# Final layer norm moved from PE/PSUM and bn_stats to ScalarE accumulators and two VectorE passes

A Trainium2 kernel in raw Bass, reviewed for correctness before it was run.

## The reference

~~~python
import jax, jax.numpy as jnp
from jax import lax
import numpy as np
D_MODEL = 1024
BATCH = 1
SEQ = 1024
DEPTH = 1
ML_WIDTH = D_MODEL // 2
ML_HEADS = 4
ML_HEAD_DIM = ML_WIDTH // ML_HEADS
ML_CHUNK = 128
G_WIDTH = D_MODEL // 4
G_HEADS = 4
G_HEAD_DIM = G_WIDTH // G_HEADS
G_CHUNK = 128
C_WIDTH = D_MODEL // 4
C_GROUPS = 4
CONV_WIDTH = 31
MIX_WIDTH = ML_WIDTH + G_WIDTH + C_WIDTH
P_IN = 4 * ML_WIDTH + 2 * ML_HEADS + 2 * G_WIDTH + 2 * C_WIDTH
N_EXPERTS = 16
N_GROUPS = 4
EXPERTS_PER_GROUP = N_EXPERTS // N_GROUPS
TOP_K = 2
D_EXPERT = D_MODEL // 2
DEEPNORM_ALPHA = (2.0 * DEPTH) ** 0.25
DEEPNORM_BETA = (8.0 * DEPTH) ** -0.25
LN_EPS = 1e-5
kernel_name = "hybrid_mlstm_gmlp_conv_groupmoe_deepnorm"
def layer_norm(x, w, b, eps=LN_EPS):
    xf = x.astype(jnp.float32)
    mu = xf.mean(-1, keepdims=True)
    var = jnp.square(xf - mu).mean(-1, keepdims=True)
    return ((xf - mu) * lax.rsqrt(var + eps) * w.astype(jnp.float32) + b.astype(jnp.float32)).astype(x.dtype)
def mlstm_chunkwise(q, k, v, i_pre, f_pre):
    B_, S_, H_, Dh = q.shape
    L = ML_CHUNK
    NC = S_ // L
    f32 = jnp.float32
    def chunks(t):
        return t.astype(f32).reshape(B_, NC, L, H_, -1).transpose(0, 3, 1, 2, 4)
    q_c = chunks(q)
    k_c = chunks(k) * (Dh ** -0.5)
    v_c = chunks(v)
    logi = i_pre.astype(f32).reshape(B_, NC, L, H_).transpose(0, 3, 1, 2)
    logf = jax.nn.log_sigmoid(f_pre.astype(f32)).reshape(B_, NC, L, H_).transpose(0, 3, 1, 2)
    b = jnp.cumsum(logf, axis=-1)
    g = b[..., -1]
    a = g[..., None] - b + logi
    def step(carry, xs):
        C, n, m = carry
        k_j, v_j, a_j, g_j = xs
        m_new = jnp.maximum(g_j + m, a_j.max(-1))
        w = jnp.exp(a_j - m_new[..., None])
        decay = jnp.exp(g_j + m - m_new)
        C_new = decay[..., None, None] * C + jnp.einsum('bhl,bhld,bhle->bhde', w, k_j, v_j)
        n_new = decay[..., None] * n + jnp.einsum('bhl,bhld->bhd', w, k_j)
        return (C_new, n_new, m_new), (C, n, m)
    init = (jnp.zeros((B_, H_, Dh, Dh), f32), jnp.zeros((B_, H_, Dh), f32), jnp.zeros((B_, H_), f32))
    xs = (jnp.moveaxis(k_c, 2, 0), jnp.moveaxis(v_c, 2, 0), jnp.moveaxis(a, 2, 0), jnp.moveaxis(g, 2, 0))
    _, (C_prev, n_prev, m_prev) = lax.scan(step, init, xs)
    C_prev = jnp.moveaxis(C_prev, 0, 2)
    n_prev = jnp.moveaxis(n_prev, 0, 2)
    m_prev = jnp.moveaxis(m_prev, 0, 2)
    causal = jnp.tril(jnp.ones((L, L), bool))
    log_d = jnp.where(causal, b[..., :, None] - b[..., None, :] + logi[..., None, :], -jnp.inf)
    log_inter = b + m_prev[..., None]
    m_row = jnp.maximum(log_inter, log_d.max(-1))
    p = jnp.einsum('bhcld,bhcsd->bhcls', q_c, k_c) * jnp.exp(log_d - m_row[..., None])
    w_inter = jnp.exp(log_inter - m_row)
    num = jnp.einsum('bhcls,bhcsd->bhcld', p, v_c) + w_inter[..., None] * jnp.einsum('bhcld,bhcde->bhcle', q_c, C_prev)
    den = p.sum(-1) + w_inter * jnp.einsum('bhcld,bhcd->bhcl', q_c, n_prev)
    h = num / jnp.maximum(jnp.abs(den), jnp.exp(-m_row))[..., None]
    return h.transpose(0, 2, 3, 1, 4).reshape(B_, S_, H_ * Dh)
def mixer(x, w_in, b_in, mlstm_norm_w, gmlp_norm_w, gmlp_norm_b, gmlp_ws, gmlp_bs,
          conv_w, conv_b, conv_norm_w, conv_norm_b, w_out):
    B_, S_, _ = x.shape
    proj = x @ w_in + b_in
    sizes = (ML_WIDTH,) * 4 + (ML_HEADS,) * 2 + (G_WIDTH,) * 2 + (C_WIDTH,) * 2
    q, k, v, o, i_pre, f_pre, gu, gv, ca, cb = jnp.split(proj, np.cumsum(sizes)[:-1].tolist(), axis=-1)
    heads = lambda t: t.reshape(B_, S_, ML_HEADS, ML_HEAD_DIM)
    h = mlstm_chunkwise(heads(q), heads(k), heads(v), i_pre, f_pre)
    hh = h.reshape(B_, S_, ML_HEADS, ML_HEAD_DIM)
    mu = hh.mean(-1, keepdims=True)
    var = jnp.square(hh - mu).mean(-1, keepdims=True)
    hh = ((hh - mu) * lax.rsqrt(var + 1e-6)).reshape(B_, S_, ML_WIDTH) * mlstm_norm_w.astype(jnp.float32)
    h_a = (jax.nn.sigmoid(o.astype(jnp.float32)) * hh).astype(x.dtype)
    u = jax.nn.gelu(gu)
    z = layer_norm(jax.nn.gelu(gv), gmlp_norm_w, gmlp_norm_b)
    z = z.reshape(B_, S_ // G_CHUNK, G_CHUNK, G_HEADS, G_HEAD_DIM)
    ws = gmlp_ws * jnp.tril(jnp.ones((G_CHUNK, G_CHUNK), gmlp_ws.dtype))
    z = jnp.einsum('hts,bcshd->bcthd', ws, z) + gmlp_bs.T[:, :, None]
    h_b = u * z.reshape(B_, S_, G_WIDTH)
    c = ca * jax.nn.sigmoid(cb)
    c = lax.conv_general_dilated(c, conv_w[:, None, :], window_strides=(1,),
                                 padding=[(CONV_WIDTH - 1, 0)],
                                 dimension_numbers=('NWC', 'WIO', 'NWC'),
                                 feature_group_count=C_WIDTH) + conv_b
    h_c = jax.nn.silu(layer_norm(c, conv_norm_w, conv_norm_b))
    return jnp.concatenate([h_a, h_b, h_c], axis=-1) @ w_out
def moe(x, router_w, router_b, w_gate, w_up, w_down):
    B_, S_, D_ = x.shape
    xt = x.reshape(B_ * S_, D_)
    s = jax.nn.sigmoid(xt.astype(jnp.float32) @ router_w.astype(jnp.float32))
    sel = s + router_b.astype(jnp.float32)
    gscore = lax.top_k(sel.reshape(-1, N_GROUPS, EXPERTS_PER_GROUP), 2)[0].sum(-1)
    gidx = jnp.argmax(gscore, axis=-1)
    in_group = (jnp.arange(N_EXPERTS) // EXPERTS_PER_GROUP)[None, :] == gidx[:, None]
    _, eidx = lax.top_k(jnp.where(in_group, sel, -jnp.inf), TOP_K)
    gate = jnp.take_along_axis(s, eidx, axis=1)
    gate = gate / gate.sum(-1, keepdims=True)
    combine = (jax.nn.one_hot(eidx, N_EXPERTS, dtype=jnp.float32) * gate[..., None]).sum(1).astype(x.dtype)
    out = jnp.zeros_like(xt)
    for e in range(N_EXPERTS):
        hid = jax.nn.silu(xt @ w_gate[e]) * (xt @ w_up[e])
        out = out + combine[:, e:e + 1] * (hid @ w_down[e])
    return out.reshape(B_, S_, D_)
def setup_inputs(seed: int = 0) -> dict:
    key = jax.random.key(seed)
    ks = jax.random.split(key, 24)
    f32 = jnp.float32
    nrm = lambda k, shape, scale: jax.random.normal(k, shape, f32) * scale
    L = DEPTH
    x = nrm(ks[0], (BATCH, SEQ, D_MODEL), 1.0)
    v_lo = 2 * ML_WIDTH
    w_in = nrm(ks[1], (L, D_MODEL, P_IN), D_MODEL ** -0.5)
    w_in = w_in.at[:, :, v_lo:v_lo + ML_WIDTH].multiply(DEEPNORM_BETA)
    f_lo = 4 * ML_WIDTH + ML_HEADS
    b_in = nrm(ks[2], (L, P_IN), 0.02).at[:, f_lo:f_lo + ML_HEADS].add(jnp.linspace(3.0, 6.0, ML_HEADS))
    mlstm_norm_w = 1.0 + nrm(ks[3], (L, ML_WIDTH), 0.02)
    gmlp_norm_w = 1.0 + nrm(ks[4], (L, G_WIDTH), 0.02)
    gmlp_norm_b = nrm(ks[5], (L, G_WIDTH), 0.02)
    gmlp_ws = nrm(ks[6], (L, G_HEADS, G_CHUNK, G_CHUNK), G_CHUNK ** -0.5)
    gmlp_bs = 1.0 + nrm(ks[7], (L, G_HEADS, G_CHUNK), 0.02)
    conv_w = nrm(ks[8], (L, CONV_WIDTH, C_WIDTH), CONV_WIDTH ** -0.5)
    conv_b = nrm(ks[9], (L, C_WIDTH), 0.02)
    conv_norm_w = 1.0 + nrm(ks[10], (L, C_WIDTH), 0.02)
    conv_norm_b = nrm(ks[11], (L, C_WIDTH), 0.02)
    w_out = nrm(ks[12], (L, MIX_WIDTH, D_MODEL), MIX_WIDTH ** -0.5 * DEEPNORM_BETA)
    ln1_w = 1.0 + nrm(ks[13], (L, D_MODEL), 0.02)
    ln1_b = nrm(ks[14], (L, D_MODEL), 0.02)
    router_w = nrm(ks[15], (D_MODEL, N_EXPERTS), D_MODEL ** -0.5)
    router_b = nrm(ks[16], (N_EXPERTS,), 0.01)
    w_gate = nrm(ks[17], (L, N_EXPERTS, D_MODEL, D_EXPERT), D_MODEL ** -0.5)
    w_up = nrm(ks[18], (L, N_EXPERTS, D_MODEL, D_EXPERT), D_MODEL ** -0.5)
    w_down = nrm(ks[19], (L, N_EXPERTS, D_EXPERT, D_MODEL), D_EXPERT ** -0.5 * DEEPNORM_BETA)
    ln2_w = 1.0 + nrm(ks[20], (L, D_MODEL), 0.02)
    ln2_b = nrm(ks[21], (L, D_MODEL), 0.02)
    return {"x": x, "w_in": w_in, "b_in": b_in, "mlstm_norm_w": mlstm_norm_w,
            "gmlp_norm_w": gmlp_norm_w, "gmlp_norm_b": gmlp_norm_b, "gmlp_ws": gmlp_ws, "gmlp_bs": gmlp_bs,
            "conv_w": conv_w, "conv_b": conv_b, "conv_norm_w": conv_norm_w, "conv_norm_b": conv_norm_b,
            "w_out": w_out, "ln1_w": ln1_w, "ln1_b": ln1_b, "router_w": router_w, "router_b": router_b,
            "w_gate": w_gate, "w_up": w_up, "w_down": w_down, "ln2_w": ln2_w, "ln2_b": ln2_b}
def reference(x, w_in, b_in, mlstm_norm_w, gmlp_norm_w, gmlp_norm_b, gmlp_ws, gmlp_bs,
              conv_w, conv_b, conv_norm_w, conv_norm_b, w_out, ln1_w, ln1_b, router_w, router_b,
              w_gate, w_up, w_down, ln2_w, ln2_b):
    for l in range(DEPTH):
        y = mixer(x, w_in[l], b_in[l], mlstm_norm_w[l], gmlp_norm_w[l], gmlp_norm_b[l], gmlp_ws[l], gmlp_bs[l],
                  conv_w[l], conv_b[l], conv_norm_w[l], conv_norm_b[l], w_out[l])
        x = layer_norm(DEEPNORM_ALPHA * x + y, ln1_w[l], ln1_b[l])
        y = moe(x, router_w, router_b, w_gate[l], w_up[l], w_down[l])
        x = layer_norm(DEEPNORM_ALPHA * x + y, ln2_w[l], ln2_b[l])
    return x
_drawn_inputs = setup_inputs
def setup_inputs(seed=0):
    import zlib
    import numpy as np
    out = dict(_drawn_inputs(seed))
    spreads = {}
    factors = {'mlstm_norm_w': 4.084,
     'gmlp_norm_w': 8.0,
     'gmlp_norm_b': 5.277,
     'gmlp_bs': 8.0,
     'conv_b': 2.928,
     'conv_norm_w': 4.363,
     'conv_norm_b': 4.345,
     'ln2_w': 2.952,
     'ln2_b': 2.749}
    for name, (base, spread) in spreads.items():
        noise = np.random.default_rng([zlib.crc32(name.encode()), seed]).standard_normal(out[name].shape)
        drawn = base * np.exp(spread * noise) if base else spread * noise
        out[name] = __import__('jax').numpy.asarray(drawn.astype(out[name].dtype))
    for name, factor in factors.items():
        out[name] = (out[name] * factor).astype(out[name].dtype)
    return out
~~~

## The kernel before

This version passed the check below.

Parts that the change does not touch are left out, as marked.

~~~python
from contextlib import ExitStack
import concourse.bass as bass
import numpy as np
from concourse import mybir
F32 = mybir.dt.float32
F32R = mybir.dt.float32r
I32 = mybir.dt.int32
BF16 = mybir.dt.bfloat16
ALU = mybir.AluOpType
AF = mybir.ActivationFunctionType
AX = mybir.AxisListType
P = 128
D = 1024
SEQ = 1024
KC = D // P
T = SEQ // P
HEADS = 4
DH = 128
MLW = HEADS * DH
GW = 256
GHD = GW // HEADS
CW = 256
TAPS = 31
NE = 16
NG = 4
EG = NE // NG
DE = 512
FC = DE // P
ALPHA = 2.0 ** 0.25
LN_EPS = 1e-5
ML_EPS = 1e-6
KSCALE = DH ** -0.5
NEG = -1.0e30
TILES_MAX = (2 * SEQ + NE * (P - 1)) // P
SMALL = 1160
UNITS = 12
C_Q, C_K, C_V, C_O, C_GATE = 0, MLW, 2 * MLW, 3 * MLW, 4 * MLW
C_GU = C_GATE + 2 * HEADS
C_GV = C_GU + GW
C_CA = C_GV + GW
GROUPS = [(C_GATE, 2 * HEADS + GW), (C_GV, GW), (C_CA, 2 * CW), (C_Q, MLW), (C_K, MLW), (C_V, MLW), (C_O, MLW)]
JOBS = 8
DH2 = DE // 2
PASSES = ((0, 0), (1, 0), (0, 1))
PRIMED = 1
ADDED = 32
class Chunk:
    def __init__(self, c, n, r):
        self.c, self.n, self.r, self.b = c, n, r, n % 2
    def plus(self, d):
        n = self.n + d
        return Chunk(self.c + d, n, self.r + (n // 2 - self.n // 2))
def chunk_steps(eng, step, own=None):
    def settled(c, n, r):
        if own:
# ... lines 56 to 68 left out
class Links:
    def __init__(self, eng, sem, name):
# ... lines 71 to 73 left out
        self.base = 0
    def done(self, ins):
        self.n += 1
        ins.then_inc(self.sem, 1)
        return self.base + self.n
    def link(self, ins):
        self.eng.wait_ge(self.sem, self.done(ins))
    def settle(self):
        if self.n:
# ... lines 83 to 85 left out
def hybrid_kernel(nc, x, w_in, b_in, mlstm_norm_w, gmlp_norm_w, gmlp_norm_b, gmlp_ws, gmlp_bs,
# ... lines 87 to 89 left out
    with ctx:
        def sb(name, shape, dt=F32):
            return ctx.enter_context(nc.sbuf_tensor(name, shape, dt))
        def sem(name):
            return ctx.enter_context(nc.semaphore(name))
        def dram(name, shape, dt=F32):
            return nc.dram_tensor(name, shape, dt, kind="Internal").ap()
# ... lines 97 to 112 left out
        WR = sb("split_weights", [P, 24576], F32R)
        XR = sb("split_rows", [P, 2, KC, P], F32R)
        HR = sb("split_hidden", [P, 2, FC, P], F32R)
# ... lines 116 to 127 left out
        NF = 9130
# ... lines 129 to 157 left out
        NC_ = T * HEADS
# ... lines 159 to 219 left out
        C = at("b", HEADS, DH + 1)
# ... lines 221 to 263 left out
        psum = ctx.enter_context(nc.psum_tensor("banks", [P, 8, 512], F32))
# ... lines 265 to 279 left out
        SMALL_LOADS = len(small_loads)
# ... lines 281 to 285 left out
        proj_done, proj_read = sem("projected"), sem("projection_read")
        act_done = sem("projection_activated")
        og_ready = sem("output_gate_ready")
        ev_out = [sem(f"spill{i}_stored") for i in range(4)]
        dve_own, act_own = sem("dve_own"), sem("act_own")
        ws_ready, ws_read = sem("ws_transposed"), sem("ws_copied")
        gv_stats, gv_rstd, z_ready, z_mixed, hb_ready, hb_out = (
            sem(n) for n in ("gv_stats", "gv_rstd", "z_ready", "z_mixed", "hb_ready", "hb_stored"))
        g_ln, g_logf, g_sums, g_u, g_uT, g_cm, g_back, g_m, g_bc, g_w, g_we, g_wk, g_nmT, g_nm, nm_out = (
            sem(n) for n in ("gate_log", "logf_ready", "gate_sums", "gate_u", "gate_u_transposed",
                             "cummax_ready", "cummax_back", "m_ready", "m_broadcast", "gate_args", "gate_weights",
                             "state_weights", "negM_transposed", "negM_rows", "negM_stored"))
        xT_free = sem("x_rows_used")
        cv_sum, cv_mid, cv_sq, cv_var, cv_rstd, cv_norm, cv_done = (
            sem(n) for n in ("conv_sums", "conv_centred", "conv_squares", "conv_variance", "conv_rstd",
                             "conv_normed", "conv_branch_done"))
        kq_in, v_in, nm_in, og_hb_in, x_in = (
            [sem(f"{n}_loaded{b}") for b in range(2)] for n in ("kq", "v", "negM", "gate_hb", "x"))
        fin_std = sem("ln2_deviation")
        y_summed, taps_done = sem("out_projection_summed"), sem("taps_done")
        ones_col = sem("value_ones_column")
        kT_ps, kT_sb, nm_masked, e_sb, st_ps, pt_sb, ii_ps, inter_sb, num_sb, vw_sb, state_ps, c_sb = (
            sem(n) for n in ("k_transposed", "kT_copied", "negM_masked", "decays_ready", "scores_ready",
                             "weighted_scores_ready", "numerators_ready", "inter_scaled", "numerators_summed",
                             "weighted_v_ready", "state_products_ready", "state_updated"))
        h_stats, h_std, ha_ready, hT_ps, xr_hi, xr_lo, y_half = (
            sem(n) for n in ("head_stats", "head_deviation", "ha_ready", "h_transposed", "h_hi", "h_lo", "out_projected"))
        r_stats, r_std, x1_ready, x1_out, x1T_ps, x1T_sb, lg_ps, lg_read = (
            sem(n) for n in ("ln1_stats", "ln1_deviation", "x1_ready", "x1_stored", "x1_transposed", "x1T_copied",
                             "logits_ready", "logits_read"))
        x1_half, x1T_half_ps, x1T_half = (sem(n) for n in ("last_x1_half_ready", "last_x1_half_transposed", "last_x1T_half_copied"))
        ln1_in = sem("ln1_rows_loaded")
        rt_exp, dispatch_ready, rank_ps, hot_ready, tok_ps, tok_ready = (
            sem(n) for n in ("router_exp", "dispatch_ready", "ranks_ready", "one_hots_ready", "tokens_summed", "tokens_ready"))
        xw_hi, xw_lo, xw_used = sem("expert_hi"), sem("expert_lo"), sem("expert_units_used")
        idx_ready, xe_in, xeT_ps, xe_hi, xe_lo = (
            sem(n) for n in ("tile_tokens_ready", "rows_gathered", "rows_transposed", "rows_hi", "rows_lo"))
        rows_filled = sem("unused_rows_filled")
        first_hot_ready, first_ps, first_tok_ready, first_T, first_hi, first_lo, ntiles_ready = (
            sem(n) for n in ("first_one_hots_ready", "first_tokens_summed", "first_tokens_ready", "first_half_transposed",
                             "first_half_hi", "first_half_lo", "tile_counts_ready"))
        gates_ready, gates_out, gate_idx_ready, gate_in, sum_index_ready, out_idx_ready, acc_done = (
            sem(n) for n in ("gates_ready", "gates_stored", "gate_tokens_ready", "gates_gathered", "sum_index_ready",
                             "tile_sums_ready", "sums_complete"))
        gate_ps, up_ps, sil_sb, hid_sb, hidT_ps, hr_hi, hr_lo, y_ps, y_sb, y_out = (
            sem(n) for n in ("gate_ready", "up_ready", "silu_ready", "hidden_ready", "hidden_transposed", "hidden_hi",
                             "hidden_lo", "down_ready", "down_copied", "down_stored"))
        fin_stats, bias_ready, fin_diag, fin_ps, out_ready, stored = (
            sem(n) for n in ("ln2_stats", "bias_parts_ready", "ln2_scales_ready", "result_summed", "result_ready", "stored"))
        block = ctx.enter_context(nc.Block())
        waits_passed = sem("waits_passed")
        def wait_apart(eng, signal, count):
            eng.wait_ge(signal, count)
            eng.sem_inc(waits_passed, 1)
        def staged_unit(n):
            return stage[:, staged_slot(n), :]
        def staged_slot(n):
            return 8 + n if n < 4 else n % 8
        def staged_count(n):
            return 16 * (1 if n < 4 else n // 8 + (1 if n % 8 < 4 else 2))
        up_bank, hidT_bank = (1, 7), (6, 0)
        WORD = T ** (NE // 2) - 1
        WOUT_SLOT = (0, 1, 2, 3, 8, 9, 10, 11)
        BEFORE = [staged_count(n) // 16 for n in (32, 33, 34, 35, 20, 21, 22, 23)] + [2] * 4
        O_BANK = (2, 3, 4, 2, 3, 4, 6, 7)
        def unit_source(e, u):
            if u < 8:
# ... lines 353 to 361 left out
        def wait_unit_used(eng, u, e, g):
            if u % 4 == 3:
                eng.wait_ge((gate_ps, up_ps, y_ps)[u // 4], (2 * g + 2) if u // 4 == 1 else (g + 1))
            else:
                eng.wait_ge(xw_used, e * 9 + (u // 4) * 3 + u % 4 + 1)
        def each_tile(eng, regs, body, own=None):
            g_reg, low, high = (eng.alloc_register(f"{regs}_{n}") for n in ("tile", "counts", "later_counts"))
            eng.reg_mov(g_reg, 0)
# ... lines 370 to 394 left out
        def load_unit(sp, e, u):
            sp.dma_start(unit_slot(u), unit_source(e, u)).then_inc(st_full[u], 16)
        def sp_experts(sp):
            sp.wait_ge(lg_ps, PRIMED + T)
            sp.wait_ge(x1_out, PRIMED + 32 * T)
            for u in range(8, UNITS):
                load_unit(sp, 0, u)
            sp.wait_ge(gates_ready, 1)
            sp.dma_start(gate_dram[P:P + SEQ, :].rearrange("(t p) e -> p t e", p=P), rt[:, 2]).then_inc(gates_out, 16)
            with sp.Fori(1, NE) as i:
                e = sp.snap(i, min_val=1, max_val=NE - 1)
                for u in range(UNITS):
                    sp.wait_ge(xw_lo, UNITS * (e - 1) + u + 1)
                    load_unit(sp, e, u)
            sp.wait_ge(xw_lo, UNITS * NE)
            sp.wait_ge(acc_done, 1)
            for t in range(T):
                sp.dma_start(final(t), acc_dram[P + t * P:P + (t + 1) * P, :]).then_inc(st_full[t], 16)
            for t in range(T):
                sp.wait_ge(out_ready, t + 1)
                sp.dma_start(out_tiles[t], final(t)).then_inc(stored, 16)
            sp.wait_ge(stored, 16 * T)
        def final(t):
            return arena[:, t * D:(t + 1) * D]
        bias_rows = whole[0:3, 0:D]
        bias_part = [arena[0:3, 8192 + i * 512:8192 + (i + 1) * 512].bitcast(BF16) for i in range(3)]
        bias_rest = arena[0:3, 9728:9728 + D]
        bias_sum = arena[0:3, 9728 + D:9728 + 2 * D]
        scales = [sil[:, i * P:(i + 1) * P] for i in range(2)]
        def pool_experts(pool, own):
            def gather(j):
                pool.wait_ge(xe_in, 16 * j)
                pool.tensor_copy(tok1, tok[:, bass.ds(j, 1)]).then_inc(idx_ready, 1)
                pool.wait_ge(xeT_ps, j)
                wait_apart(pool, idx_ready, j)
                pool.indirect_dma_start(out=xe, out_offset=None, in_=x1_dram,
                                        in_offset=bass.IndirectOffsetOnAxis(ap=tok1, axis=0)).then_inc(xe_in, 16)
            def gather_gates(j, first=False):
                if not first:
                    pool.wait_ge(gate_in, 16 * j)
                pool.tensor_copy(tok_gate, tok[:, bass.ds(j, 1)]).then_inc(gate_idx_ready, 1)
                wait_apart(pool, gate_idx_ready, j + 1)
                pool.indirect_dma_start(out=gate_rows, out_offset=None, in_=gate_dram,
                                        in_offset=bass.IndirectOffsetOnAxis(ap=tok_gate, axis=0)).then_inc(gate_in, 16)
            def add_rows(g):
                pool.wait_ge(y_out, ADDED + 16 * g)
                pool.tensor_copy(tok_out, tok_sums[:, bass.ds(g, 1)]).then_inc(out_idx_ready, 1)
                pool.wait_ge(y_sb, PRIMED + g + 1)
                wait_apart(pool, out_idx_ready, g + 1)
                pool.indirect_dma_start(out=acc_dram, out_offset=bass.IndirectOffsetOnAxis(ap=tok_out, axis=0), in_=ys,
                                        in_offset=None, compute_op=ALU.add).then_inc(y_out, 16)
            def body(e, g, last, more):
                if more or not last:
# ... lines 448 to 460 left out
            for i, src in enumerate((ln2_w[0], ln2_b[0])):
                pool.dma_start(ln2[:, i, :], src.partition_broadcast(P)).then_inc(y_out, 16)
            pool.wait_ge(sum_index_ready, 1)
            pool.wait_ge(ntiles_ready, 1)
# ... lines 465 to 469 left out
        def pe_experts(pe):
# ... lines 471 to 524 left out
                            last = pe.matmul(bank(2 + half), HR[:, hx, f, :], wd[:, hw, f, half * 512:half * 512 + 512],
                                             start=(f == 0 and i == 0), stop=(f == FC - 1 and i == 2))
                    if last_tile and f < FC - 1:
                        last.then_inc(xw_used, 1)
                last.then_inc(y_ps, 1)
            pe.wait_ge(xe_in, 16)
            for k in range(KC):
                last = pe.transpose(psum[:, 4 + k // 4, (k % 4) * P:(k % 4 + 1) * P], xe[:, k:D:KC], ident[:, :])
                if k == KC // 2 - 1:
                    last.then_inc(first_T, 1)
            last.then_inc(xeT_ps, 1)
            pe.wait_ge(hot_ready, 1)
            for i in range(2 * T):
                last = pe.matmul(bank(2)[:, 0:64], hot_lo[:, i, :], hot_hi[:, i, :], start=(i == 0), stop=(i == 2 * T - 1))
            last.then_inc(tok_ps, 1)
            pe.wait_ge(ntiles_ready, 1)
            pe.wait_ge(xw_lo, 4)
            each_tile(pe, "pe", body)
            pe.wait_ge(bias_ready, 1)
            for t in range(T):
                if t >= 3:
                    pe.wait_ge(out_ready, t - 2)
                for half in range(2):
                    pe.matmul(bank(2 * (t % 3) + half), ones_bf[0:3, :], bias_rows[:, half * 512:half * 512 + 512], start=True, stop=False)
                pe.wait_ge(fin_diag, t + 1)
                for half in range(2):
                    last = pe.matmul(bank(2 * (t % 3) + half), scales[t % 2], final(t)[:, half * 512:half * 512 + 512], start=False, stop=True)
                last.then_inc(fin_ps, 1)
        def expert_hi(act, e, u, before):
            act.wait_ge(st_full[u], (e + (BEFORE[u] + 1)) * 16)
            if before:
                wait_unit_used(act, u, *before)
            act.activation(unit_split(u, 0), unit_slot(u), AF.Copy).then_inc(xw_hi, 1)
        def expert_lo(dve, e, u, count):
            dve.wait_ge(xw_hi, count)
            dve.tensor_tensor(unit_split(u, 1), unit_slot(u), unit_split(u, 0).bitcast(F32), ALU.subtract).then_inc(xw_lo, 1)
        def act_experts(act, own):
            def split_hi(e, u, before):
                expert_hi(act, e, u, before)
            act.wait_ge(lg_read, PRIMED + T)
            act.activation(rt[:, 0], logits, AF.Exp, scale=-1.0).then_inc(rt_exp, 1)
            for u in range(4, UNITS):
                split_hi(0, u, None)
            def rows_hi(j):
                act.wait_ge(xeT_ps, j + 1)
                act.activation(XR[:, 0], psum[:, 4:6, :].rearrange("p a (k n) -> p (a k) n", n=P), AF.Copy).then_inc(xe_hi, 1)
            for half, transposed, signal in ((0, first_T, first_hi), (1, xeT_ps, xe_hi)):
                act.wait_ge(transposed, 1)
                act.activation(XR[:, 0, half * 4:half * 4 + 4, :], bank(4 + half).rearrange("p (k n) -> p k n", n=P), AF.Copy).then_inc(signal, 1)
            def hidden_hi(g, a):
                act.wait_ge(hidT_ps, 2 * g + a + 1)
                act.activation(HR[:, 0, 2 * a:2 * a + 2], bank(hidT_bank[a])[:, 0:DH2].rearrange("p (f n) -> p f n", f=2), AF.Copy).then_inc(hr_hi, 1)
            def body(e, g, last_tile, more):
                def split(*units):
# ... lines 579 to 581 left out
                act.wait_ge(gate_ps, g + 1)
                act.activation(sil, bank(0), AF.Silu).then_inc(sil_sb, 1)
                split(0, 1)
                hidden_hi(g, 0)
                split(2)
                hidden_hi(g, 1)
                split(3)
                act.wait_ge(up_ps, 2 * g + 2)
                rows_hi(g + 1)
                split(4, 5, 6, 7)
                act.wait_ge(y_ps, g + 1)
                act.wait_ge(y_out, ADDED + g * 16)
                act.wait_ge(gate_in, g * 16 + 16)
                act.activation(ys, psum[:, 2:4, :].rearrange("p a n -> p (a n)"), AF.Copy,
                               scale=gate_rows[:, bass.ds(e, 1)]).then_inc(y_sb, 1)
                split(8, 9, 10, 11)
            act.wait_ge(ntiles_ready, 1)
            each_tile(act, "act", body, own)
            def result(t):
                act.wait_ge(fin_ps, t + 1)
                act.activation(final(t), psum[:, 2 * (t % 3):2 * (t % 3) + 2, :].rearrange("p a n -> p (a n)"), AF.Copy).then_inc(out_ready, 1)
            for t in range(T):
                act.wait_ge(fin_stats, t + 1)
                act.activation(rs_f[:, t:t + 1], mv_f[:, t, 1:2], AF.Sqrt, bias=LN_EPS / ALPHA ** 2).then_inc(fin_std, 1)
                if t > 0:
                    result(t - 1)
            result(T - 1)
        def dve_experts(dve, own):
            def rtv(i):
                return rt[:, i]
            def grp(v):
                return v.rearrange("p t (g e) -> p (t g) e", g=NG)
            def over(v, n):
                return v.unsqueeze(2).to_broadcast([P, T, n])
            dve.wait_ge(rt_exp, 1)
            dve.wait_ge(small_in, 16 * SMALL_LOADS)
            own.link(dve.tensor_scalar(rtv(0), rtv(0), 1.0, None, ALU.add))
            own.link(dve.reciprocal(rtv(0), rtv(0)))
            own.link(dve.tensor_tensor(rtv(1), rtv(0), rb.unsqueeze(1).to_broadcast([P, T, NE]), ALU.add))
            v = grp(rtv(1))
            dve.tensor_tensor(pairs[:, :, 0:3], v[:, :, 0:3], v[:, :, 1:4], ALU.add)
            dve.tensor_tensor(pairs[:, :, 3:5], v[:, :, 0:2], v[:, :, 2:4], ALU.add)
            own.link(dve.tensor_tensor(pairs[:, :, 5:6], v[:, :, 0:1], v[:, :, 3:4], ALU.add))
            own.link(dve.tensor_reduce(gsc.rearrange("p t g -> p (t g)"), pairs, AX.X, ALU.max))
            def first_max(dst, src, desc, n):
# ... lines 627 to 657 left out
            own.link(dve.reciprocal(mx, mx))
            dve.scalar_tensor_tensor(rtv(2), rtv(2), 1.0 / ALPHA, over(mx, NE), ALU.mult, ALU.mult).then_inc(gates_ready, 1)
            own.link(dve.tensor_tensor(more_than, cnt[:, 0:1, :].rearrange("p a e -> p (a e)").unsqueeze(2).to_broadcast([P, NE, T - 1]),
                                       i_thr.unsqueeze(1).to_broadcast([P, NE, T - 1]), ALU.is_gt))
# ... lines 662 to 685 left out
            for half, copied, signal in ((0, first_hi, first_lo), (1, xe_hi, xe_lo)):
                dve.wait_ge(copied, 1)
                dve.tensor_tensor(XR[:, 1, half * 4:half * 4 + 4, :], bank(4 + half).rearrange("p (k n) -> p k n", n=P),
                                  XR[:, 0, half * 4:half * 4 + 4, :].bitcast(F32), ALU.subtract).then_inc(signal, 1)
            dve.wait_ge(tok_ps, 1)
            own.link(dve.tensor_copy(tok_sum, bank(2)[:, 0:64]))
# ... lines 692 to 697 left out
            def rows_lo(j):
                dve.wait_ge(xe_hi, j + 1)
                dve.tensor_tensor(XR[:, 1], psum[:, 4:6, :].rearrange("p a (k n) -> p (a k) n", n=P), XR[:, 0].bitcast(F32),
                                  ALU.subtract).then_inc(xe_lo, 1)
            for u in range(4, UNITS):
                split_lo(0, u)
            dve.wait_ge(ntiles_ready, 1)
            def hidden(g, a):
                half = slice(a * DH2, (a + 1) * DH2)
                dve.wait_ge(up_ps, 2 * g + a + 1)
                dve.wait_ge(sil_sb, g + 1)
                dve.tensor_tensor(hid[:, half], sil[:, half], bank(up_bank[a])[:, 0:DH2], ALU.mult).then_inc(hid_sb, 1)
            def hidden_lo(g, a):
                dve.wait_ge(hr_hi, 2 * g + a + 1)
                dve.tensor_tensor(HR[:, 1, 2 * a:2 * a + 2], bank(hidT_bank[a])[:, 0:DH2].rearrange("p (f n) -> p f n", f=2),
                                  HR[:, 0, 2 * a:2 * a + 2].bitcast(F32), ALU.subtract).then_inc(hr_lo, 1)
            def body(e, g, last_tile, more):
                def split(*units):
                    if last_tile and more:
                        for u in units:
                            split_lo(e + 1, u)
                hidden(g, 0)
                split(0)
                hidden_lo(g, 0)
                hidden(g, 1)
                split(1)
                hidden_lo(g, 1)
                split(2, 3)
                rows_lo(g + 1)
                split(4, 5, 6, 7, 8, 9, 10, 11)
            each_tile(dve, "dve", body, own)
            dve.wait_ge(y_out, ADDED)
            b, b_rest = ln2[0:3, 1, :], bias_rest
            own.link(dve.tensor_copy(bias_part[0], b))
            own.link(dve.tensor_tensor(b_rest, b, bias_part[0], ALU.subtract))
            own.link(dve.tensor_copy(bias_part[1], b_rest))
            own.link(dve.tensor_tensor(b_rest, b_rest, bias_part[1], ALU.subtract))
            own.link(dve.tensor_copy(bias_part[2], b_rest))
            own.link(dve.tensor_scalar(bias_sum, bias_part[0], ident[0:3, 0:1], None, ALU.mult))
            own.link(dve.scalar_tensor_tensor(bias_sum, bias_part[1], ident[0:3, 1:2], bias_sum, ALU.mult, ALU.add))
            dve.scalar_tensor_tensor(bias_rows, bias_part[2], ident[0:3, 2:3], bias_sum, ALU.mult, ALU.add).then_inc(bias_ready, 1)
            for t in range(T):
                dve.wait_ge(st_full[t], 16 * (BEFORE[t] + NE + 1))
                for i in range(2):
                    last = dve.bn_stats(st_c[:, i, :], final(t)[:, i * 512:(i + 1) * 512])
                wait_apart(dve, dve_own, own.done(last))
                dve.bn_aggr(mv_f[:, t, :], st_c).then_inc(fin_stats, 1)
                dve.wait_ge(fin_stats, t + 1)
                own.link(dve.scalar_tensor_tensor(final(t), final(t), mv_f[:, t, 0:1], ln2[:, 0, :], ALU.subtract, ALU.mult))
                r = rs_f[:, t:t + 1]
                dve.wait_ge(fin_std, t + 1)
                own.link(dve.reciprocal(r, r))
                if t >= 2:
                    dve.wait_ge(fin_ps, t - 1)
                dve.tensor_scalar(scales[t % 2], ident[:, :], r, None, ALU.mult).then_inc(fin_diag, 1)
        @block.sync
        def _(sp):
            def load_x_tile(t):
                sp.dma_start(stage[:, t, :], x_tiles[t]).then_inc(st_full[t], 16)
            load_x_tile(0)
            n = 0
            for c0, width in GROUPS:
                for u in range(4):
                    if 4 <= n < 12:
                        sp.wait_ge(xt_ready, n % 8 + 1)
                    elif n >= 12:
                        sp.wait_ge(w_lo, n - 8 + 1)
                    sp.dma_start(staged_unit(n)[:, 0:2 * width].rearrange("p (k n) -> p k n", k=2),
                                 win_v[:, 2 * u:2 * u + 2, c0:c0 + width]).then_inc(st_full[staged_slot(n)], 16)
                    n += 1
                if n == 4:
                    for t in range(1, T):
                        load_x_tile(t)
            def load_wout(ks):
                for k in ks:
                    sp.dma_start(stage[:, WOUT_SLOT[k], :], wout_v[k]).then_inc(st_full[WOUT_SLOT[k]], 16)
            sp.wait_ge(w_lo, n)
            load_wout(range(4))
# ... lines 776 to 922 left out
        def _(pe):
            pe.wait_ge(made, 2)
            def transpose_x(t):
                pe.wait_ge(st_full[t], 16)
                if t >= 2:
                    pe.wait_ge(xt_lo, t - 1)
# ... lines 929 to 931 left out
                last.then_inc(xt_ready, 1)
            def group(g, width, features, turn=0, first=False, jobs=range(JOBS)):
                for j in jobs:
                    if not (first and j < 4):
# ... lines 936 to 960 left out
            pe.wait_ge(small_in, 16 * SMALL_LOADS)
            pe.transpose(bank(5)[:, 0:80], packed, ident[0:80, 0:80]).then_inc(ws_ready, 1)
            group(1, GROUPS[1][1], False)
            pe.wait_ge(g_logf, 1)
            pe.matmul(bank(5)[:, 0:NC_], tri[:, :], gt[:, 2, :], start=True, stop=True)
            pe.matmul(bank(5)[:, NC_:2 * NC_], ones[:, :], gt[:, 2, :], start=True, stop=True).then_inc(g_sums, 1)
            group(2, GROUPS[2][1], True, turn=2)
            pe.wait_ge(g_u, 1)
            pe.transpose(bank(5)[0:NC_, 128:256], uS, ident[:, :])
            pe.transpose(bank(5)[0:NC_, 256:384], gt[:, 6, :], ident[:, :]).then_inc(g_uT, 1)
            group(3, GROUPS[3][1], True)
            pe.wait_ge(g_cm, 1)
            pe.transpose(bank(5)[:, 384:384 + NC_], gT[0:NC_, 0, :], ident[0:NC_, 0:NC_])
            pe.transpose(bank(5)[0:1, 448:448 + NC_], gT[0:NC_, 1, 0:1], ident[0:NC_, 0:NC_]).then_inc(g_back, 1)
            pe.wait_ge(z_ready, 1)
            pe.wait_ge(ws_read, 1)
            for h in range(HEADS - 1):
                pe.matmul(bank((4, 6, 7)[h]), wsT[:, h, :], gvs[:, :, h * GHD:(h + 1) * GHD], start=True, stop=True).then_inc(z_mixed, 1)
            group(4, GROUPS[4][1], False)
            pe.wait_ge(hb_ready, 1)
            pe.matmul(bank(4), wsT[:, HEADS - 1, :], gvs[:, :, (HEADS - 1) * GHD:HEADS * GHD], start=True, stop=True).then_inc(z_mixed, 1)
            pe.wait_ge(g_m, 1)
            pe.matmul(bank(5)[:, 64:64 + 2 * NC_], ones[0:1, :], grow[0:1, 1:3, :], start=True, stop=True).then_inc(g_bc, 1)
            group(5, GROUPS[5][1], False)
            def gate_product(j, ks=range(KC)):
# ... lines 986 to 1000 left out
            pe.wait_ge(g_w, 1)
            pe.transpose(bank(5)[0:NC_, 0:P], gt[:, 0, :], ident[:, :]).then_inc(g_nmT, 1)
            def channel_sums(src, signal):
                for half in range(2):
# ... lines 1005 to 1149 left out
        def _(act):
            own = Links(act, act_own, "act_links")
            def x_hi(t):
                act.wait_ge(xt_ready, t + 1)
                b = 4 + 2 * (t % 2)
                act.activation(xT[:, 0, :, t * P:(t + 1) * P], psum[:, b:b + 2, :].rearrange("p a (k n) -> p (a k) n", n=P),
                               AF.Copy).then_inc(xt_hi, 1)
            def split_hi(g, u):
                n, width = 4 * g + u, GROUPS[g][1]
                act.wait_ge(st_full[staged_slot(n)], staged_count(n))
                if g and u < 3:
                    act.wait_ge(w_free, 3 * (g - 1) + u + 1)
                elif g:
                    act.wait_ge(proj_done, JOBS * g)
                act.activation(wc[:, 0, 2 * u:2 * u + 2, 0:width],
                               staged_unit(n)[:, 0:2 * width].rearrange("p (k n) -> p k n", k=2), AF.Copy).then_inc(w_hi, 1)
            act.dma_start(*first_bias).then_inc(bias_in, 16)
            x_hi(0)
# ... lines 1168 to 1170 left out
            for g in range(2):
# ... lines 1172 to 1179 left out
                if g == 0:
                    own.link(act.activation(gt[:, 0, :].rearrange("p (t h) -> p t h", t=T), gates[:, :, HEADS:2 * HEADS], AF.Abs))
                    own.link(act.activation(gt[:, 0, :], gt[:, 0, :], AF.Exp, scale=-1.0))
                    act.activation(gt[:, 1, :], gt[:, 0, :], AF.Ln, bias=1.0).then_inc(g_ln, 1)
            for j in range(4):
                act.wait_ge(proj_read, 2 * JOBS + j + 1)
# ... lines 1186 to 1188 left out
            own.link(act.activation(rs_a, mv_a[:, :, 1], AF.Ln, bias=LN_EPS))
            act.activation(rs_a, rs_a, AF.Exp, scale=-0.5).then_inc(gv_rstd, 1)
            for u in range(4):
                split_hi(3, u)
# ... lines 1193 to 1201 left out
            act.wait_ge(g_nmT, 1)
            act.activation(gT[0:NC_, 2, :], bank(5)[0:NC_, 0:P], AF.Copy).then_inc(g_nm, 1)
            def copy_kT(ch):
                act.wait_ge(kT_ps, ch.c + 1)
                act.activation(kT, bank(0).rearrange("p (h n) -> p h n", h=HEADS), AF.Copy).then_inc(kT_sb, 1)
            for j in range(1, 4):
                output_gate(j)
# ... lines 1209 to 1215 left out
            own.link(act.activation(cv[:, 0, :], psum[:, 6:8, :].rearrange("p a n -> p (a n)"), AF.Ln, scale=1.0 / CW, bias=LN_EPS))
            act.activation(cv[:, 0, :], cv[:, 0, :], AF.Exp, scale=-0.5).then_inc(cv_rstd, 1)
            def split_wout(ks):
                for k in ks:
                    s = WOUT_SLOT[k]
                    act.wait_ge(st_full[s], 16 * BEFORE[s])
                    if k < KC - 1:
                        act.wait_ge(xT_free, k + 1)
                    else:
                        act.wait_ge(proj_done, JOBS * 7)
                    act.activation(wo[:, 0, k, :], stage[:, s, :], AF.Copy).then_inc(w_hi, 1)
            def decays(ch):
                act.wait_ge(nm_masked, ch.c + 1)
# ... lines 1229 to 1241 left out
            def deviation(dst, var, eps, stats, count, signal):
                act.wait_ge(stats, count)
                act.activation(dst, var, AF.Sqrt, bias=eps).then_inc(signal, 1)
            def copy_x1T(ch):
                if ch.n == T - 1:
                    act.wait_ge(x1T_half_ps, 1)
                    act.wait_ge(lg_ps, PRIMED + ch.c)
                    act.activation(x1T[:, 0:512], bank(2), AF.Copy).then_inc(x1T_half, 1)
                    act.wait_ge(x1T_ps, PRIMED + ch.c + 1)
                    act.activation(x1T[:, 512:D], bank(3), AF.Copy).then_inc(x1T_sb, 1)
                    return
                act.wait_ge(x1T_ps, PRIMED + ch.c + 1)
                act.wait_ge(lg_ps, PRIMED + ch.c)
                act.activation(x1T, psum[:, 2:4, :].rearrange("p a n -> p (a n)"), AF.Copy).then_inc(x1T_sb, 1)
            def split_h(ch):
                hi = XRb[ch.b][:, 0]
# ... lines 1258 to 1261 left out
                act.activation(hi[:, 4:6, :], bank(1)[:, 0:256].rearrange("p (h n) -> p h n", h=2), AF.Copy)
                act.activation(hi[:, 6:8, :], acc[:, :, bass.ds(ch.c * P, P)], AF.Copy).then_inc(xr_hi, 1)
            def step(ch):
                n = ch.n
# ... lines 1266 to 1308 left out
        def _(dve):
            own = Links(dve, dve_own, "dve_links")
            own.link(dve.memset(gT[:, 2, :], 0.0))
            def x_lo(t):
                dve.wait_ge(xt_hi, t + 1)
                b = 4 + 2 * (t % 2)
                dve.tensor_tensor(xT[:, 1, :, t * P:(t + 1) * P], psum[:, b:b + 2, :].rearrange("p a (k n) -> p (a k) n", n=P),
                                  xT[:, 0, :, t * P:(t + 1) * P].bitcast(F32), ALU.subtract).then_inc(xt_lo, 1)
            def split_lo(g, u):
                n, width = 4 * g + u, GROUPS[g][1]
                dve.wait_ge(w_hi, n + 1)
                dve.tensor_tensor(wc[:, 1, 2 * u:2 * u + 2, 0:width],
                                  staged_unit(n)[:, 0:2 * width].rearrange("p (k n) -> p k n", k=2),
                                  wc[:, 0, 2 * u:2 * u + 2, 0:width].bitcast(F32), ALU.subtract).then_inc(w_lo, 1)
            x_lo(0)
            for u in range(4):
# ... lines 1325 to 1332 left out
            for g in range(2):
                for t in range(T):
# ... lines 1335 to 1348 left out
                    if g == 1 and t == 3:
                        dve.wait_ge(g_ln, 1)
                        dve.scalar_tensor_tensor(tab(2), f_pre, 0.0, tab(1), ALU.min, ALU.subtract).then_inc(g_logf, 1)
                if g == 0:
                    dve.wait_ge(small_in, 16 * SMALL_LOADS)
# ... lines 1354 to 1423 left out
            def gate_args():
# ... lines 1425 to 1431 left out
                dve.scalar_tensor_tensor(w4[:, 3, :], gt[:, 3, :], -1.0, gt[:, 7, :], ALU.mult, ALU.subtract)
                dve.tensor_scalar(gt[:, 0, :], gt[:, 7, :], -1.0, None, ALU.mult).then_inc(g_w, 1)
            def weigh_og(j):
                s = j % 4
                dve.wait_ge(act_done, 2 * T + 4 + j + 1)
                dve.tensor_tensor(ev[:, s, :], ev[:, s, :], mlw, ALU.mult).then_inc(og_ready, 1)
            def split_wout(ks):
                for k in ks:
                    dve.wait_ge(w_hi, 28 + k + 1)
                    dve.tensor_tensor(wo[:, 1, k, :], stage[:, WOUT_SLOT[k], :], wo[:, 0, k, :].bitcast(F32), ALU.subtract).then_inc(w_lo, 1)
            def weigh_scores(ch):
                v = nm[ch.b]
# ... lines 1444 to 1459 left out
            def divide(ch):
# ... lines 1461 to 1468 left out
                for h in range(HEADS):
                    last = dve.bn_stats(st_b[:, h, :], ha[:, h, :])
                wait_apart(dve, dve_own, own.done(last))
                for h in range(HEADS):
                    last = dve.bn_aggr(mv_b[:, h, :], st_b[:, h, :])
# ... lines 1474 to 1485 left out
            for g in range(3, 7):
                for j in range(JOBS):
# ... lines 1488 to 1496 left out
                    elif g == 3:
                        dve.tensor_scalar(ev[:, s % 4, :], bank(j % 4), bq_fm[:, j // 2:j // 2 + 1], None, ALU.add).then_inc(proj_read, 1)
                    else:
                        dve.tensor_tensor(ev[:, s % 4, :], bank(j % 4), b_tm[:, g - 2, :], ALU.add).then_inc(proj_read, 1)
# ... lines 1501 to 1629 left out
_INS = ["x", "w_in", "b_in", "mlstm_norm_w", "gmlp_norm_w", "gmlp_norm_b", "gmlp_ws", "gmlp_bs", "conv_w", "conv_b",
        "conv_norm_w", "conv_norm_b", "w_out", "ln1_w", "ln1_b", "router_w", "router_b", "w_gate", "w_up", "w_down",
        "ln2_w", "ln2_b"]
def kernel(**inputs):
# ... lines 1634 to 1637 left out
    for name in _INS:
        a = np.ascontiguousarray(inputs[name])
        arrays[f"in_{name}"] = a
        args.append(nc.dram_tensor(f"in_{name}", a.shape, mybir.dt.from_np(a.dtype), kind="ExternalInput").ap())
    args.append(nc.dram_tensor("out_dram", (1, SEQ, D), F32, kind="ExternalOutput").ap())
# ... lines 1643 to 1646 left out
~~~

## The change

The closing layer norm no longer goes through TensorE, three-part bf16 bias rows and PSUM. ScalarE now forms the negated mean of each row tile with an accumulating Copy, then the sum of squared deviations with an accumulating Square, then the deviation with Sqrt. VectorE finishes each tile in place with two `scalar_tensor_tensor` passes, one applying mean and weight and one applying the reciprocal deviation and bias. ScalarE issues the mean of tile i ahead of the squares of tile i-1, so the two engines pipeline over the eight tiles.

~~~diff
--- before.py
+++ after.py
@@ -300,9 +300,8 @@
             sem(n) for n in ("conv_sums", "conv_centred", "conv_squares", "conv_variance", "conv_rstd",
                              "conv_normed", "conv_branch_done"))
         kq_in, v_in, nm_in, og_hb_in, x_in = (
             [sem(f"{n}_loaded{b}") for b in range(2)] for n in ("kq", "v", "negM", "gate_hb", "x"))
-        fin_std = sem("ln2_deviation")
         y_summed, taps_done = sem("out_projection_summed"), sem("taps_done")
         ones_col = sem("value_ones_column")
         kT_ps, kT_sb, nm_masked, e_sb, st_ps, pt_sb, ii_ps, inter_sb, num_sb, vw_sb, state_ps, c_sb = (
             sem(n) for n in ("k_transposed", "kT_copied", "negM_masked", "decays_ready", "scores_ready",
@@ -329,10 +328,10 @@
                              "tile_sums_ready", "sums_complete"))
         gate_ps, up_ps, sil_sb, hid_sb, hidT_ps, hr_hi, hr_lo, y_ps, y_sb, y_out = (
             sem(n) for n in ("gate_ready", "up_ready", "silu_ready", "hidden_ready", "hidden_transposed", "hidden_hi",
                              "hidden_lo", "down_ready", "down_copied", "down_stored"))
-        fin_stats, bias_ready, fin_diag, fin_ps, out_ready, stored = (
-            sem(n) for n in ("ln2_stats", "bias_parts_ready", "ln2_scales_ready", "result_summed", "result_ready", "stored"))
+        fin_mean, fin_std, out_ready, stored = (
+            sem(n) for n in ("ln2_means", "ln2_deviations", "result_ready", "stored"))
         block = ctx.enter_context(nc.Block())
         waits_passed = sem("waits_passed")
         def wait_apart(eng, signal, count):
             eng.wait_ge(signal, count)
@@ -415,13 +414,9 @@
                 sp.dma_start(out_tiles[t], final(t)).then_inc(stored, 16)
             sp.wait_ge(stored, 16 * T)
         def final(t):
             return arena[:, t * D:(t + 1) * D]
-        bias_rows = whole[0:3, 0:D]
-        bias_part = [arena[0:3, 8192 + i * 512:8192 + (i + 1) * 512].bitcast(BF16) for i in range(3)]
-        bias_rest = arena[0:3, 9728:9728 + D]
-        bias_sum = arena[0:3, 9728 + D:9728 + 2 * D]
-        scales = [sil[:, i * P:(i + 1) * P] for i in range(2)]
+        terms = [work[:, o:o + D] for o in (0, D, 3072)]
         def pool_experts(pool, own):
             def gather(j):
                 pool.wait_ge(xe_in, 16 * j)
                 pool.tensor_copy(tok1, tok[:, bass.ds(j, 1)]).then_inc(idx_ready, 1)
@@ -539,18 +534,8 @@
             last.then_inc(tok_ps, 1)
             pe.wait_ge(ntiles_ready, 1)
             pe.wait_ge(xw_lo, 4)
             each_tile(pe, "pe", body)
-            pe.wait_ge(bias_ready, 1)
-            for t in range(T):
-                if t >= 3:
-                    pe.wait_ge(out_ready, t - 2)
-                for half in range(2):
-                    pe.matmul(bank(2 * (t % 3) + half), ones_bf[0:3, :], bias_rows[:, half * 512:half * 512 + 512], start=True, stop=False)
-                pe.wait_ge(fin_diag, t + 1)
-                for half in range(2):
-                    last = pe.matmul(bank(2 * (t % 3) + half), scales[t % 2], final(t)[:, half * 512:half * 512 + 512], start=False, stop=True)
-                last.then_inc(fin_ps, 1)
         def expert_hi(act, e, u, before):
             act.wait_ge(st_full[u], (e + (BEFORE[u] + 1)) * 16)
             if before:
                 wait_unit_used(act, u, *before)
@@ -596,17 +581,20 @@
                                scale=gate_rows[:, bass.ds(e, 1)]).then_inc(y_sb, 1)
                 split(8, 9, 10, 11)
             act.wait_ge(ntiles_ready, 1)
             each_tile(act, "act", body, own)
-            def result(t):
-                act.wait_ge(fin_ps, t + 1)
-                act.activation(final(t), psum[:, 2 * (t % 3):2 * (t % 3) + 2, :].rearrange("p a n -> p (a n)"), AF.Copy).then_inc(out_ready, 1)
-            for t in range(T):
-                act.wait_ge(fin_stats, t + 1)
-                act.activation(rs_f[:, t:t + 1], mv_f[:, t, 1:2], AF.Sqrt, bias=LN_EPS / ALPHA ** 2).then_inc(fin_std, 1)
-                if t > 0:
-                    result(t - 1)
-            result(T - 1)
+            def minus_mean(i):
+                act.wait_ge(st_full[i], 16 * (BEFORE[i] + NE + 1))
+                act.activation(terms[i % 2], final(i), AF.Copy, scale=-1.0 / D, accum_out=mv_f[:, i, 0:1]).then_inc(fin_mean, 1)
+            def deviation_of_squares(i):
+                act.wait_ge(fin_mean, i + 1)
+                own.link(act.activation(terms[2], final(i), AF.Square, bias=mv_f[:, i, 0:1], accum_out=mv_f[:, i, 1:2]))
+                act.activation(rs_f[:, i:i + 1], mv_f[:, i, 1:2], AF.Sqrt, scale=1.0 / D, bias=LN_EPS / ALPHA ** 2).then_inc(fin_std, 1)
+            minus_mean(0)
+            for i in range(1, T):
+                minus_mean(i)
+                deviation_of_squares(i - 1)
+            deviation_of_squares(T - 1)
         def dve_experts(dve, own):
             def rtv(i):
                 return rt[:, i]
             def grp(v):
@@ -726,31 +714,14 @@
                 rows_lo(g + 1)
                 split(4, 5, 6, 7, 8, 9, 10, 11)
             each_tile(dve, "dve", body, own)
             dve.wait_ge(y_out, ADDED)
-            b, b_rest = ln2[0:3, 1, :], bias_rest
-            own.link(dve.tensor_copy(bias_part[0], b))
-            own.link(dve.tensor_tensor(b_rest, b, bias_part[0], ALU.subtract))
-            own.link(dve.tensor_copy(bias_part[1], b_rest))
-            own.link(dve.tensor_tensor(b_rest, b_rest, bias_part[1], ALU.subtract))
-            own.link(dve.tensor_copy(bias_part[2], b_rest))
-            own.link(dve.tensor_scalar(bias_sum, bias_part[0], ident[0:3, 0:1], None, ALU.mult))
-            own.link(dve.scalar_tensor_tensor(bias_sum, bias_part[1], ident[0:3, 1:2], bias_sum, ALU.mult, ALU.add))
-            dve.scalar_tensor_tensor(bias_rows, bias_part[2], ident[0:3, 2:3], bias_sum, ALU.mult, ALU.add).then_inc(bias_ready, 1)
-            for t in range(T):
-                dve.wait_ge(st_full[t], 16 * (BEFORE[t] + NE + 1))
-                for i in range(2):
-                    last = dve.bn_stats(st_c[:, i, :], final(t)[:, i * 512:(i + 1) * 512])
-                wait_apart(dve, dve_own, own.done(last))
-                dve.bn_aggr(mv_f[:, t, :], st_c).then_inc(fin_stats, 1)
-                dve.wait_ge(fin_stats, t + 1)
-                own.link(dve.scalar_tensor_tensor(final(t), final(t), mv_f[:, t, 0:1], ln2[:, 0, :], ALU.subtract, ALU.mult))
-                r = rs_f[:, t:t + 1]
-                dve.wait_ge(fin_std, t + 1)
+            for i in range(T):
+                v, r = final(i), rs_f[:, i:i + 1]
+                dve.wait_ge(fin_std, i + 1)
+                dve.scalar_tensor_tensor(v, v, mv_f[:, i, 0:1], ln2[:, 0, :], ALU.add, ALU.mult)
                 own.link(dve.reciprocal(r, r))
-                if t >= 2:
-                    dve.wait_ge(fin_ps, t - 1)
-                dve.tensor_scalar(scales[t % 2], ident[:, :], r, None, ALU.mult).then_inc(fin_diag, 1)
+                dve.scalar_tensor_tensor(v, v, r, ln2[:, 1, :], ALU.mult, ALU.add).then_inc(out_ready, 1)
         @block.sync
         def _(sp):
             def load_x_tile(t):
                 sp.dma_start(stage[:, t, :], x_tiles[t]).then_inc(st_full[t], 16)
~~~

## The check

The check is the build for the chip, then a run in the instruction-level simulator with its race detector on. The run must end, and the outputs must be finite and agree with the reference within bounds. The ways it can end:

A. it passes
B. a data race: two accesses to the same memory (SBUF, PSUM or DRAM) that nothing orders, a PSUM bank conflict among them
C. a semaphore race: a wait that different increments can meet, or an increment or clear that is not ordered with a wait and can change what the wait sees
D. deadlock or hang: instructions wait on each other for ever, whether the build finds the cycle, the simulator stops, or the run times out
E. NaN or inf turns up in an output or on the way
F. wrong values: finite, but they differ from the reference by more than the check allows
G. a read of memory that was never written or still holds another tile's data, or an access out of bounds
H. the build refuses the kernel: no space, an operand or instruction that the hardware rules do not allow, or a check of the builder such as low-precision accumulation
I. the chip stops the program with an error

## The review, before the run

**Scratch `terms` (least trust).** `terms = [work[:, o:o + D] for o in (0, D, 3072)]` overlays a buffer whose layout is not shown. These columns hold results nobody reads, so only aliasing matters.

- Transient tenants are ordered. ACT's first write follows `act.wait_ge(st_full[i], 16 * (BEFORE[i] + NE + 1))`. SP issues that load only after `xw_lo` reaches `UNITS * NE` and after `acc_done`.
- `ys` should have drained by then, assuming Pool raises `acc_done` after its last `y_out`.
- `sil` and `hid` are read before `hidT_ps`, and ACT waits on that itself. `xe` is read before `xeT_ps`, which `rows_hi(g + 1)` waits for.
- DVE's last `rows_lo` touches `XR` and PSUM, which are separate from `work`.
- The open question is whether `ln2`, `mv_f` or `rs_f` lies in 0:2048 or 3072:4096. Skipping 2048:3072 suggests the offsets were picked around live data, but no visible line proves it.

**Reuse of `terms` on ACT.** The order is mean(0), mean(1), squares(0), mean(2), squares(1), and so on. `terms[0]` is rewritten by mean(2), after squares(0) waited for `fin_mean >= 1`. `terms[1]` is rewritten by mean(3), after `fin_mean >= 2`. `terms[2]` is rewritten only after `own.link` on the previous Square. All of these are ordered.

**`mv_f`.** Column 0 is written by mean(i) and read as the Square bias after `act.wait_ge(fin_mean, i + 1)`. Column 1 is written by Square's accumulator and read by Sqrt after `own.link`. DVE reads column 0 after `fin_std`, which is later than both. Different i use disjoint bytes.

**`final(i)`.** ACT reads it twice. DVE's in-place write waits for `fin_std >= i + 1`, incremented by a Sqrt that issues only after the linked Square completed. So the write-after-read is closed.

The second DVE pass reads what the first wrote, and only the reciprocal between them is linked. Completion is in order on that engine, and the passing version relies on the same rule: only the last `pairs` write is linked before the reduce. The link also covers `r`.

**Semaphore counts.** `fin_mean`, `fin_std` and `out_ready` each get eight increments from one engine and are awaited at i+1, up to 8. SP's `out_ready` wait is unchanged and its producer is now DVE alone. The `st_full` target matches the old DVE wait: the last expert waits for 16·(BEFORE+16), and the final load adds 16. `y_out >= 32` covers both `ln2` DMAs, which broadcast to all partitions, so using `ln2[:, 1, :]` on 128 rows is initialised.

**Deadlock.** SP issues all eight final loads before its first `out_ready` wait. ACT depends on the loads and its own signals, and DVE on ACT. PE now ends after `each_tile`, and none of the visible remaining code waits for the removed PE signals. There is no cycle.

**`own` on ACT after the tile loop.** ACT now links after `each_tile(act, "act", body, own)`. The previous version already did this on DVE through the same helper, so the base count should hold.

**Operands.** The scalars are `[P,1]` fp32 pointers and all tensors start at partition 0. Copy with an immediate scale takes no bias, and Square takes a pointer bias. The Trainium skill's ScalarE page lists bias, scale and an accumulator output among what ACTIVATE takes. The accumulator must overwrite its destination, which is the ordinary sum form. PSUM is no longer touched here.

**Numerics.** Copy with scale -1/D sums to the negated mean, and DVE adds it. The variance is two-pass with scale 1/D and eps/ALPHA², which matches accumulated rows already divided by ALPHA. The result is (v-mean)·w·r+b, all in fp32.

Every visible suspicion closes. What remains is the hidden layout of `work` and the handling of `accum_out`.

A 71%, B 8%, C 2%, D 3%, E 2%, F 6%, G 3%, H 4%, I 1%.

Forecast: A

## The result

The version passed the check. It also gave the right result on a Trainium2 chip.

## An earlier try

An earlier version of this change failed with a data race:

~~~text
RaceCondition: Single-core race (core 0)
WRITE(work) without proper synchronization with prior op WRITE(work) which is Activation instruction #522, but this WRITE is only synchronized with Activation instructions through #521.
Prior Instruction I-4859 : ACT Activation wait:S[stage0_loaded]>=352 out=[dt.float32@work_set+3072:[[9130, 128], [1, 1024]], dt.float32@small_set+511:[[1160, 128], [1, 1]]] in=[dt.float32@arena_set:[[14400, 128], [1, 1024]], 0, -0.0009765625, 0] func=ActivationFunctionType.Copy  update:S[ln2_means]++1
Current Instruction I-4861 : ACT Activation wait:S[stage1_loaded]>=352 out=[dt.float32@work_set+3072:[[9130, 128], [1, 1024]], dt.float32@small_set+513:[[1160, 128], [1, 1]]] in=[dt.float32@arena_set+1024:[[14400, 128], [1, 1024]], 0, -0.0009765625, 0] func=ActivationFunctionType.Copy  update:S[ln2_means]++1
~~~

From that version to this one:

~~~diff
--- before.py
+++ after.py
@@ -409,19 +409,19 @@
             sp.wait_ge(acc_done, 1)
             for t in range(T):
                 sp.dma_start(final(t), acc_dram[P + t * P:P + (t + 1) * P, :]).then_inc(st_full[t], 16)
             for t in range(T):
                 sp.wait_ge(out_ready, t + 1)
                 sp.dma_start(out_tiles[t], final(t)).then_inc(stored, 16)
             sp.wait_ge(stored, 16 * T)
         def final(t):
             return arena[:, t * D:(t + 1) * D]
-        terms = work[:, 3072:3072 + D]
+        terms = [work[:, o:o + D] for o in (0, D, 3072)]
         def pool_experts(pool, own):
             def gather(j):
                 pool.wait_ge(xe_in, 16 * j)
                 pool.tensor_copy(tok1, tok[:, bass.ds(j, 1)]).then_inc(idx_ready, 1)
                 pool.wait_ge(xeT_ps, j)
                 wait_apart(pool, idx_ready, j)
                 pool.indirect_dma_start(out=xe, out_offset=None, in_=x1_dram,
                                         in_offset=bass.IndirectOffsetOnAxis(ap=tok1, axis=0)).then_inc(xe_in, 16)
             def gather_gates(j, first=False):
@@ -578,22 +578,22 @@
                 act.wait_ge(y_out, ADDED + g * 16)
                 act.wait_ge(gate_in, g * 16 + 16)
                 act.activation(ys, psum[:, 2:4, :].rearrange("p a n -> p (a n)"), AF.Copy,
                                scale=gate_rows[:, bass.ds(e, 1)]).then_inc(y_sb, 1)
                 split(8, 9, 10, 11)
             act.wait_ge(ntiles_ready, 1)
             each_tile(act, "act", body, own)
             def minus_mean(i):
                 act.wait_ge(st_full[i], 16 * (BEFORE[i] + NE + 1))
-                act.activation(terms, final(i), AF.Copy, scale=-1.0 / D, accum_out=mv_f[:, i, 0:1]).then_inc(fin_mean, 1)
+                act.activation(terms[i % 2], final(i), AF.Copy, scale=-1.0 / D, accum_out=mv_f[:, i, 0:1]).then_inc(fin_mean, 1)
             def deviation_of_squares(i):
                 act.wait_ge(fin_mean, i + 1)
-                own.link(act.activation(terms, final(i), AF.Square, bias=mv_f[:, i, 0:1], accum_out=mv_f[:, i, 1:2]))
+                own.link(act.activation(terms[2], final(i), AF.Square, bias=mv_f[:, i, 0:1], accum_out=mv_f[:, i, 1:2]))
                 act.activation(rs_f[:, i:i + 1], mv_f[:, i, 1:2], AF.Sqrt, scale=1.0 / D, bias=LN_EPS / ALPHA ** 2).then_inc(fin_std, 1)
             minus_mean(0)
             for i in range(1, T):
                 minus_mean(i)
                 deviation_of_squares(i - 1)
             deviation_of_squares(T - 1)
         def dve_experts(dve, own):
             def rtv(i):
                 return rt[:, i]
~~~

## Why

The riskiest place is the scratch that ScalarE fills and nobody reads. Both `minus_mean` and `deviation_of_squares` must name a full-width output to obtain the accumulator, so every call writes 1024 columns of `work`.

The earlier try decides this point. It had one buffer, `terms = work[:, 3072:3072 + D]`. The race names two Copy instructions that both write `work_set+3072`. The first reads `arena_set` at 0 and accumulates into `small_set+511`. The second reads `arena_set+1024` and accumulates into `small_set+513`. With `final(t)` at `t * D` and two `mv_f` columns per tile, these are `minus_mean(0)` and `minus_mean(1)`.

The code calls them one after the other: `minus_mean(0)` before the loop, then `minus_mean(i)` at i=1. Between them ACT waits only for the load of `final(1)`, which says nothing about the first Copy. The tool says the second write was synchronized with Activation instructions only through #521, while the first Copy is #522. Same-engine issue order did not count as ordering, even for discarded data.

The present version writes `terms[i % 2]` for the means and `terms[2]` for the squares.

- **Copy(0) and Copy(1)** write columns 0:1024 and 1024:2048, so they no longer meet.
- **Copy(2)** reuses `terms[0]`. Before it, `deviation_of_squares(0)` executed `act.wait_ge(fin_mean, i + 1)` with value 1, which Copy(0) meets.
- **Copy(3)** reuses `terms[1]` after the wait for 2. Later trips repeat this.
- **Square(0)** waits only for Copy(0), while Copy(1) may still be in flight. `terms[2]` keeps the two apart.
- **Each later Square** rewrites `terms[2]` after the previous Square's `own.link`.

By the same count, separating only the two Copy buffers and leaving the squares in the buffer of Copy(1) would have left a second overlap. That was not run.

The accumulators are ordered by value as well. `fin_mean` stands between the Copy and the Square that takes `mv_f[:, i, 0:1]` as bias. `own.link` stands between the Square and the Sqrt that reads `mv_f[:, i, 1:2]`. Dropping the link would let Sqrt read an accumulator still being written (not run).

On VectorE the first pass writes `v` in place. ACT's readers of `final(i)` are finished, because `fin_std` comes from a Sqrt issued after the linked Square. The second pass reads `v` after `own.link(dve.reciprocal(r, r))`. That link is on a later instruction of the same engine and therefore covers the first pass too. Placing the reciprocal first would leave the two passes over `v` with no wait between them (not run).

The numbers hold because the signs and scales match. The Copy carries -1/1024, printed as `-0.0009765625`, so `mv_f` column 0 is minus the mean. Square adds it as bias, and VectorE uses `ALU.add` where the old code had `ALU.subtract`. Sqrt restores the mean with `scale=1.0 / D`. The epsilon is divided by `ALPHA ** 2` because the gates were scaled by `1.0 / ALPHA`.

The semaphore counts match: `fin_mean`, `fin_std` and `out_ready` each rise by one per tile to 8. The printed load target 352 equals 16·(5+16+1) for the first tile.

The error text puts `mv_f` in `small_set`, so it does not overlap `work`. Where `ln2` and `rs_f` lie is not visible. The pass shows that no harmful overlap was found, without showing the layout. The earlier report names one conflict, so it does not tell whether others stood behind it.

## On a chip

A statistic read without a wait can come out stale on silicon: the Trainium skill's page "VectorE: DVE Perf Modes" reports such stale reads without a semaphore, including a ScalarE accumulator output used as the next instruction's scale. Here the code places `fin_mean` and `own.link` between producer and reader, and the Trainium2 run gave the right result.

## The review in hindsight

The forecast was right. The deciding step was "**Reuse of `terms` on ACT.**", which listed the order mean(0), mean(1), squares(0), mean(2) and matched each rewrite to a `fin_mean` wait or to `own.link`. The first two of these, mean(0) and mean(1), are the pair that raced in the earlier try with a single buffer.

The DVE step was also sound: it saw that only the reciprocal is linked, and used the linking of the last `pairs` write as precedent.

The review marked two points as open. Whether `mv_f` lies in `work` is answered by the earlier error text, which names `small_set`. That the accumulator must overwrite its destination is supported by the passing values. There is no real flaw. It did not spell out that squares(0) runs while mean(1) may be unfinished, which is why the third buffer matters.

## What to carry to other kernels

When an instruction is used for its accumulator, its discarded full-width output is still a write, and two such writes to one scratch on the same engine need a wait or an explicit drain between them, or separate buffers. After reordering calls to overlap work, list the instructions in issue order and name, for each reuse of scratch, the wait that covers the previous writer. A wait or an explicit drain between an accumulator's writer and its reader is needed even on one engine.
